# A change to a kernel

A Trainium2 kernel in Tile. Each change is traced through the code before it is run; then its result is given, and at the end why.

## The inputs

From the reference program:

~~~python
D_MODEL = 1024
BATCH = 1
SEQ = 1024
DEPTH = 1
N_META = 16
LEAD = 128
PAD = LEAD - N_META
EPS = 1e-6
GLA_HEADS = 4
GLA_DK = D_MODEL // 2
GLA_DV = D_MODEL
GLA_HK = GLA_DK // GLA_HEADS
GLA_HV = GLA_DV // GLA_HEADS
GLA_RANK = 16
GLA_NORMALIZER = 16.0
GLA_CHUNK = 64
SWA_HQ = 16
SWA_HKV = 2
SWA_HD = 64
SWA_GRP = SWA_HQ // SWA_HKV
SWA_WINDOW = 128
SWA_BLOCK = 128
SSD_DINNER = 2 * D_MODEL
SSD_HEADDIM = 64
SSD_HEADS = SSD_DINNER // SSD_HEADDIM
SSD_GROUPS = 4
SSD_HPG = SSD_HEADS // SSD_GROUPS
SSD_DSTATE = 128
SSD_CONV = 4
SSD_CHUNK = 128
SSD_XBC = SSD_DINNER + 2 * SSD_GROUPS * SSD_DSTATE
N_BRANCH = 3
D_FF = 4 * D_MODEL
IN_SIZES = (GLA_DK, GLA_DK, GLA_DV, GLA_DV, GLA_RANK,
            SWA_HQ * SWA_HD, SWA_HKV * SWA_HD, SWA_HKV * SWA_HD,
            SSD_DINNER, SSD_XBC, SSD_HEADS,
            N_BRANCH * D_MODEL)
N_IN = sum(IN_SIZES)
kernel_name = "hybrid_gla_swa_ssd_gated_merge"
_first_inputs = setup_inputs
~~~

The reference program's inputs, by name, type and shape:

~~~text
x: float32 [1, 1024, 1024]
meta_tokens: float32 [16, 1024]
norm_mix: float32 [1, 1024]
w_in: float32 [1, 1024, 12592]
b_gate: float32 [1, 3072]
gla_w_gate_up: float32 [1, 16, 512]
gla_b_gate_up: float32 [1, 512]
gla_norm: float32 [1, 256]
swa_sinks: float32 [1, 16]
ssd_conv_w: float32 [1, 4, 3072]
ssd_conv_b: float32 [1, 3072]
ssd_dt_bias: float32 [1, 32]
ssd_A_log: float32 [1, 32]
ssd_D: float32 [1, 32]
ssd_norm: float32 [1, 2048]
w_branch_gla: float32 [1, 1024, 1024]
w_branch_swa: float32 [1, 1024, 1024]
w_branch_ssd: float32 [1, 2048, 1024]
w_out: float32 [1, 1024, 1024]
norm_mlp: float32 [1, 1024]
w_mlp_in: float32 [1, 1024, 4096]
w_mlp_out: float32 [1, 4096, 1024]
final_norm: float32 [1024]
~~~

## The kernel

This version passes the check below. Parts that the changes do not touch are left out, as marked.

~~~python
from contextlib import ExitStack
import concourse.bass as bass
import concourse.tile as tile
from concourse import mybir
from concourse.masks import make_identity
from concourse._compat import with_exitstack
F32 = mybir.dt.float32
F32R = mybir.dt.float32r
U32 = mybir.dt.uint32
AF = mybir.ActivationFunctionType
ALU = mybir.AluOpType
PSUM = bass.MemoryType.PSUM
DRAM = bass.MemoryType.DRAM
P = 128
D = 1024
KD = D // P
SEQ = 1024
NM = 16
T = NM + SEQ
NT = SEQ // P
EPS = 1e-6
GQ, GK, GV, GR, GLR = 0, 512, 1024, 2048, 3072
SQ, SK, SV = 3088, 4112, 4240
MZ, MX, MDT, GATE = 4368, 6416, 9488, 9520
MB, MC = MX + 2048, MX + 2560
PIECES = ((0, 346), (346, 346), (692, 348))
CONV_PIECES = ((0, 346), (342, 350), (688, 352))
HALVES = ((NM, 512), (NM + 512, 512))
NEG = -1e38
ZA = 2
FG, FS, FE, FA = (1, 1, 1, 0), (1, 0, 1, 1), (1, 1, 1, 1), (0, 1)
HP = 600
def up(ap, axis, shape):
    return ap.unsqueeze(axis).broadcast_to(shape)
@with_exitstack
def hybrid_layer_kernel(ctx, tc, x, meta_tokens, norm_mix, w_in, b_gate, gla_w_gate_up, gla_b_gate_up,
                        gla_norm, swa_sinks, ssd_conv_w, ssd_conv_b, ssd_dt_bias, ssd_A_log, ssd_D, ssd_norm,
                        w_branch_gla, w_branch_swa, w_branch_ssd, w_out, norm_mlp, w_mlp_in, w_mlp_out,
                        final_norm, out):
    nc = tc.nc
    sub, add, mult, amax, amin = ALU.subtract, ALU.add, ALU.mult, ALU.max, ALU.min
    x2d = x[0]
    w_in2 = w_in[0]
    w_in_v = w_in2.rearrange("(k p) c -> p k c", p=P)
    out2d = out[0]
    const = ctx.enter_context(tc.tile_pool(name="const", bufs=1))
    wp = ctx.enter_context(tc.tile_pool(name="wp", bufs=2))
    dram = ctx.enter_context(tc.tile_pool(name="dram", bufs=1, space=DRAM))
    p1 = ctx.enter_context(ExitStack())
    acc = p1.enter_context(tc.tile_pool(name="acc", bufs=3, space=PSUM))
    sm = ctx.enter_context(tc.tile_pool(name="sm", bufs=4))
    def acc_tile():
        return acc.tile([P, 512], F32, tag="acc", name="acc_ps")
    def bank(pool, tag, bufs):
        return pool.tile([P, 512], F32, tag=tag, name=f"ps_{tag}", bufs=bufs)
    def bank_pool(name):
        return tc.tile_pool(name=name, bufs=1, space=PSUM, reuse_waits="tile")
    ident = const.tile([P, P], F32, name="ident")
    make_identity(nc, ident)
    mhalf = const.tile([P, 8], F32, name="mhalf")
    nc.gpsimd.memset(mhalf, -0.5)
    causal = const.tile([P, P], F32, name="causal")
    nc.gpsimd.memset(causal, 1.0)
    nc.gpsimd.affine_select(out=causal, in_=causal, pattern=[[1, P]], compare_op=ALU.is_ge, fill=0.0,
                            base=0, channel_multiplier=-1)
    causal_u = causal.bitcast(U32)
    def rstd_of(ss, n, name, rows=P, cols=1):
        ms = sm.tile([P, 8], F32, tag="ms", name="ms")
        nc.vector.tensor_scalar(ms[:rows, :cols], ss, 1.0 / n, EPS, op0=mult, op1=add)
        rs = sm.tile([P, 8], F32, tag="rs", name=name)
        nc.gpsimd.tensor_tensor(rs[:rows, :cols], ms[:rows, :cols], mhalf[:rows, :cols], ALU.pow)
        return rs[:rows, :cols]
    vec_src = ((norm_mlp, 8), (gla_norm, 2), (ssd_norm, 16), (b_gate, 24),
               (gla_b_gate_up, 4), (ssd_conv_b, 24))
    NV = sum(n for _, n in vec_src)
    vecs = const.tile([P, NV], F32, name="vecs")
    cw = const.tile([P, 4, 24], F32, name="cw")
# ... lines 78 to 82 left out
    def vec(nm, i):
        return vecs[:, offs[nm] + i:offs[nm] + i + 1]
    ogla = [dram.tile([P, SEQ], F32, name=f"ogla{i}") for i in range(8)]
    oswa = [dram.tile([256, SEQ], F32, name=f"oswa{i}") for i in range(4)]
    ossd = [dram.tile([512, SEQ], F32, name=f"ossd{g}") for g in range(4)]
    gated = [dram.tile([P, SEQ], F32, name=f"gate{i}") for i in range(24)]
    zd = [dram.tile([SEQ, 512], F32, name=f"zd{i}") for i in range(4)]
    acs_d = dram.tile([32, SEQ], F32, name="acs_d")
    dec_d = dram.tile([32, NT], F32, name="dec_d")
    def w_split(loads, cols, scales=None):
        raw = wp.tile([P, 2048], F32, tag="raw", name="w_raw")
        loads(raw)
        hi = wp.tile([P, 2048], F32R, tag="whi", name="w_hi")
        lo = wp.tile([P, 2048], F32R, tag="wlo", name="w_lo")
        if scales is not None:
            n = cols // len(scales)
            for i, sc in enumerate(scales):
                c = slice(i * n, (i + 1) * n)
                nc.scalar.activation(hi[:, c], raw[:, c], AF.Copy, scale=sc)
                nc.vector.scalar_tensor_tensor(out=lo[:, c], in0=raw[:, c], scalar=sc, in1=hi[:, c].bitcast(F32),
                                               op0=mult, op1=sub)
            return hi, lo
        h = cols // 2
        for c in (slice(0, h), slice(h, cols)):
            nc.scalar.copy(hi[:, c], raw[:, c])
            nc.vector.tensor_tensor(lo[:, c], raw[:, c], hi[:, c].bitcast(F32), sub)
        return hi, lo
    def w_cols(view, ranges, scales=None):
        tot = sum(n for _, n in ranges)
        def loads(raw):
            rv = raw[:, :KD * tot].rearrange("p (k c) -> p k c", k=KD)
            o = 0
            for c, n in ranges:
                nc.sync.dma_start(rv[:, :, o:o + n], view[:, :, c:c + n])
                o += n
        hi, lo = w_split(loads, KD * tot, scales)
        return (hi[:, :KD * tot].rearrange("p (k c) -> p k c", k=KD),
                lo[:, :KD * tot].rearrange("p (k c) -> p k c", k=KD))
    def mm3(ps, pairs):
        n = len(pairs)
        for i, (lh, ll, rh, rl) in enumerate(pairs):
            nc.tensor.matmul(ps, lhsT=lh, rhs=rh, start=(i == 0), stop=False)
            nc.tensor.matmul(ps, lhsT=lh, rhs=rl, start=False, stop=False)
            nc.tensor.matmul(ps, lhsT=ll, rhs=rh, start=False, stop=(i == n - 1))
    def evac_split(hi, lo, ps, scale):
        nc.scalar.activation(hi, ps, AF.Copy, scale=scale)
        nc.vector.scalar_tensor_tensor(out=lo, in0=ps, scalar=scale, in1=hi.bitcast(F32), op0=mult, op1=sub)
    with p1:
        hp = p1.enter_context(tc.tile_pool(name="hp", bufs=1, side="right"))
        fp = p1.enter_context(tc.tile_pool(name="fp", bufs=2, side="right"))
        hh = [hp.tile([P, T], F32R, name=f"hh{k}") for k in range(KD)]
        hl = [hp.tile([P, T], F32R, name=f"hl{k}") for k in range(KD)]
        def fm(w, off, width, pieces, evac):
            whi, wlo = w
            for c0, n in pieces:
                ps = acc_tile()
                mm3(ps[:width, :n], [(whi[:, k, off:off + width], wlo[:, k, off:off + width],
                                      hh[k][:, c0:c0 + n], hl[k][:, c0:c0 + n]) for k in range(KD)])
                evac(ps[:width, :n], c0, n)
        def tm(w, off, width, c0, n):
            whi, wlo = w
            ps = acc_tile()
            o = ps[:n, :width]
            for k in range(KD):
                h_h, h_l = hh[k][:, c0:c0 + n], hl[k][:, c0:c0 + n]
                nc.tensor.matmul(o, lhsT=h_h, rhs=whi[:, k, off:off + width], start=(k == 0), stop=False)
                nc.tensor.matmul(o, lhsT=h_h, rhs=wlo[:, k, off:off + width], start=False, stop=False)
                nc.tensor.matmul(o, lhsT=h_l, rhs=whi[:, k, off:off + width], start=False, stop=(k == KD - 1))
            return o
        def zw(g, i):
            return w_cols(w_in_v, ((MZ + g * 512 + i * 256, 256),))
        def zgen(g):
            for i in range(2):
                w = w_first if g == 0 and i == 0 else zw(g, i)
                for t in range(NT):
                    st = fp.tile([P, 256], F32, tag="zs", name="zst")
                    nc.scalar.activation(st, tm(w, 0, 256, NM + t * P, P), AF.Silu)
                    nc.scalar.dma_start(zd[g][t * P:(t + 1) * P, i * 256:(i + 1) * 256], st)
                    yield
        def ggen():
            for i in range(12):
                w = w_cols(w_in_v, ((GATE + i * 256, 256),))
                for j in range(2):
                    for piece in HALVES:
                        def ev(ps, c0, n, ct=2 * i + j):
                            st = fp.tile([P, 512], F32, tag="gs", name="gst")
                            nc.scalar.activation(st, ps, AF.Identity, bias=vec("bgate", ct))
                            nc.scalar.dma_start(gated[ct][:, c0 - NM:c0 - NM + n], st)
                        fm(w, j * P, P, (piece,), ev)
                yield
        zfillers = [zgen(g) for g in range(4)]
        gfiller = ggen()
        def run(it, n):
            for _ in range(n):
                if next(it, 0) == 0:
                    return
        def zfill(n, g=0):
            run(zfillers[g], n)
        def fill(n):
            run(gfiller, n)
        with tc.tile_pool(name="n1", bufs=9, reuse_waits="tile") as n1, bank_pool("bn1") as bk:
            def load_rows(src, rows):
                xt = n1.tile([P, D], F32, tag="xt", name="xt")
                nc.sync.dma_start(xt[:rows], src)
                return xt
            def norm_rows(xt, rows):
                h = n1.tile([P, D], F32, tag="h", name="h", bufs=6)
                ss = sm.tile([P, 1], F32, tag="ss", name="ss")
                nc.scalar.activation(h[:rows], xt[:rows], AF.Square, accum_out=ss[:rows])
                rs = rstd_of(ss[:rows], D, "rs1", rows)
                nc.vector.tensor_scalar(h[:rows], xt[:rows], rs, None, op0=mult)
                return h
            def group(t0, t1):
                hs = [norm_rows(xts[t], P) for t in range(t0, t1)]
                c0, n = NM + t0 * P, (t1 - t0) * P
                for k in range(KD):
                    ps = bank(bk, "a", 5)
                    for i, h in enumerate(hs):
                        nc.tensor.transpose(out=ps[:, i * P:(i + 1) * P], in_=h[:, k * P:(k + 1) * P],
                                            identity=ident)
                    evac_split(hh[k][:, c0:c0 + n], hl[k][:, c0:c0 + n], ps[:, :n], nmix[:, k:k + 1])
            xts = [load_rows(x2d[:P, :], P)]
            rows8 = n1.tile([8, P], F32, name="nrows", bufs=1)
            nc.sync.dma_start(rows8, norm_mix[0].rearrange("(k p) -> k p", p=P))
            w_first = zw(0, 0)
            xts += [load_rows(x2d[t * P:(t + 1) * P, :], P) for t in range(1, 4)]
            nmix = n1.tile([P, 8], F32, name="nmix", bufs=1)
            ps = bank(bk, "a", 5)
            nc.tensor.transpose(out=ps[:, :8], in_=rows8, identity=ident[:8, :8])
            nc.vector.tensor_copy(nmix, ps[:, :8])
            group(0, 1)
            rows = n1.tile([P, P], F32, name="vrows", bufs=1)
            r0 = 0
            for src, n in vec_src:
                nc.sync.dma_start(rows[r0:r0 + n, :], src[0].rearrange("(k p) -> k p", p=P))
                r0 += n
            ps = bank(bk, "a", 5)
            nc.tensor.transpose(out=ps[:, :NV], in_=rows[:NV, :], identity=ident[:NV, :NV])
            nc.vector.tensor_copy(vecs, ps[:, :NV])
            rows2 = n1.tile([P, P], F32, name="vrows2", bufs=1)
            nc.sync.dma_start(rows2[:96, :], ssd_conv_w[0].rearrange("j (k p) -> (j k) p", p=P))
            ps = bank(bk, "a", 5)
            nc.tensor.transpose(out=ps[:, :96], in_=rows2[:96, :], identity=ident[:96, :96])
            nc.vector.tensor_copy(cw.rearrange("p j k -> p (j k)"), ps[:, :96])
            group(1, 4)
            zfill(4)
            xts += [load_rows(x2d[t * P:(t + 1) * P, :], P) for t in range(4, NT)]
            group(4, 8)
            hm = norm_rows(load_rows(meta_tokens, NM), NM)
            for k in range(KD):
                ps = bank(bk, "a", 5)
                nc.tensor.transpose(out=ps[:, :NM], in_=hm[:NM, k * P:(k + 1) * P], identity=ident[:NM, :NM])
                evac_split(hh[k][:, :NM], hl[k][:, :NM], ps[:, :NM], nmix[:, k:k + 1])
            zfill(ZA)
        def gla():
            gc = es.enter_context(tc.tile_pool(name="gc", bufs=1, reuse_waits="tile"))
            gp = es.enter_context(tc.tile_pool(name="gp", bufs=1, reuse_waits="tile"))
            bk = es.enter_context(bank_pool("bgla"))
            wup = gc.tile([16, 512], F32, name="wup")
            nc.scalar.dma_start(wup, gla_w_gate_up[0])
            reset = gc.tile([P, T], F32, name="reset")
            nc.gpsimd.memset(reset, 1.0)
            nc.gpsimd.memset(reset[:, 0:1], 0.0)
            nc.gpsimd.memset(reset[:, NM:].rearrange("p (c t) -> p c t", t=64)[:, :, 0:1], 0.0)
            ats = []
            for i in range(3):
                a = gc.tile([P, P], F32, name=f"at{i}")
                nc.gpsimd.memset(a, 0.0)
                ats.append(a)
            for h in range(4):
                z = gp.tile([P, T], F32, tag="z", name="z")
                az = gp.tile([P, T], F32, tag="az", name="az")
                for c0, n in PIECES:
# ... lines 256 to 259 left out
                    nc.vector.tensor_scalar(z[:, c0:c0 + n], ps[:, :n], vec("bgk", h), 0.0, op0=add, op1=amin)
                nc.scalar.activation(az, az, AF.Exp, scale=-1.0)
                nc.scalar.activation(az, az, AF.Ln, bias=1.0)
                nc.vector.tensor_tensor(z, z, az, sub)
                G = gp.tile([P, T], F32, tag="G", name="G")
# ... lines 265 to 271 left out
                eg = gp.tile([P, SEQ], F32, tag="az", name="eg")
                nc.scalar.activation(eg, G[:, NM:], AF.Exp, scale=s16)
                kst = gp.tile([P, 8, 2, 64], F32, tag="kst", name="kst")
                kx = gp.tile([P, 8, 2, 64], F32, tag="kx", name="kx")
                ka = gp.tile([P, 8, 64], F32, tag="ka", name="ka")
                km = gp.tile([P, NM], F32, tag="km", name="km")
# ... lines 278 to 280 left out
                nc.vector.tensor_scalar(km, G[:, 0:NM], G[:, NM - 1:NM], -1.0, op0=sub, op1=mult)
                nc.scalar.activation(kx[:, :, 0, :], kx[:, :, 0, :], AF.Exp, scale=s16)
                nc.scalar.activation(kx[:, :, 1, :], Go, AF.Exp, scale=-s16)
                nc.scalar.activation(ka, Ge, AF.Exp, scale=-s16)
                nc.scalar.activation(kst, kst, AF.Exp, scale=s16)
                nc.scalar.activation(km, km, AF.Exp, scale=s16)
                egr = eg.rearrange("p (a b t) -> p a b t", b=2, t=64)
                dab = gp.tile([P, 8], F32, tag="dab", name="dab")
# ... lines 289 to 291 left out
                vm = gp.tile([NM, 256], F32, tag="vm", name="vm")
                nc.scalar.copy(vm, tm(wv, 0, 256, 0, NM))
                for t in range(NT):
                    vtt = gp.tile([P, 256], F32, tag="vt", name="vt", bufs=8)
                    nc.scalar.copy(vtt, tm(wv, 0, 256, NM + t * P, P))
                    vt.append(vtt)
                wr = w_cols(w_in_v, ((GR + h * 256, 256),))
                rt = []
                for t in range(NT):
                    rtt = gp.tile([P, 256], F32, tag="rt", name="rt", bufs=8)
                    nc.scalar.activation(rtt, tm(wr, 0, 256, NM + t * P, P), AF.Silu)
                    rt.append(rtt)
                wqk = w_cols(w_in_v, ((GK + h * P, P), (GQ + h * P, P)))
                kT = gp.tile([P, T], F32, tag="z", name="kT")
                def ek(ps, c0, n):
                    nc.scalar.copy(kT[:, c0:c0 + n], ps)
# ... lines 308 to 313 left out
                qd = gp.tile([P, SEQ], F32, tag="qd", name="qd")
                def eq(ps, c0, n):
                    nc.vector.scalar_tensor_tensor(out=qd[:, c0 - NM:c0 - NM + n], in0=ps, scalar=float(P) ** -0.5,
                                                   in1=eg[:, c0 - NM:c0 - NM + n], op0=mult, op1=mult)
                fm(wqk, P, P, HALVES, eq)
                qdr = qd.rearrange("p (a b t) -> p a b t", b=2, t=64)
                qx = gp.tile([P, 8, 2, 64], F32, tag="qx", name="qx")
                nc.gpsimd.tensor_copy(qx[:, :, 0, :], qdr[:, :, 0, :])
                nc.vector.tensor_tensor(qx[:, :, 1, :], qdr[:, :, 1, :], up(egr[:, :, 0, 63], 2, s8), mult)
                ktm = gp.tile([P, 8, P], F32, tag="ktm", name="ktm")
# ... lines 324 to 329 left out
                kmt = gp.tile([NM, P], F32, tag="kmt", name="kmt")
# ... lines 331 to 338 left out
                S = gp.tile([P, 256], F32, tag="S", name="S", bufs=2)
                nc.vector.tensor_copy(S, ps[:, :256])
                ogs = []
                for p in range(8):
# ... lines 343 to 355 left out
                    if p < 7:
                        psS = bank(bk, "S", 1)
                        nc.tensor.matmul(psS[:, :256], lhsT=ktm[:, p, :], rhs=vt[p], start=True, stop=True)
                        S2 = gp.tile([P, 256], F32, tag="S", name="S", bufs=2)
                        nc.vector.scalar_tensor_tensor(out=S2, in0=S, scalar=dab[:, p:p + 1], in1=psS[:, :256],
                                                       op0=mult, op1=add)
                        S = S2
                    og = gp.tile([P, 256], F32, tag="og", name="og", bufs=5)
                    ss = sm.tile([P, 1], F32, tag="ss", name="gss")
                    nc.scalar.activation(og, o, AF.Square, accum_out=ss)
                    rs = rstd_of(ss, 256, "grs")
                    nc.vector.scalar_tensor_tensor(out=og, in0=o, scalar=rs, in1=rt[p], op0=mult, op1=mult)
                    ogs.append(og)
                    if p % 4 == 3:
                        for c in range(2):
# ... lines 371 to 374 left out
                            st = gp.tile([P, 512], F32, tag="st", name="gst", bufs=2)
                            nc.scalar.activation(st, ps, AF.Copy, scale=vec("ngla", c))
                            nc.scalar.dma_start(ogla[2 * h + c][:, (p - 3) * P:(p + 1) * P], st)
                hpr.__exit__(None, None, None)
        def swa():
            sc = es.enter_context(tc.tile_pool(name="sc", bufs=1, reuse_waits="tile"))
            sp = es.enter_context(tc.tile_pool(name="sp", bufs=2, reuse_waits="tile"))
            bk = es.enter_context(bank_pool("bswa"))
            sinks = sc.tile([P, 16], F32, name="sinks")
            nc.scalar.dma_start(sinks, swa_sinks[0].partition_broadcast(P))
            m1 = sc.tile([P, 256], F32, name="m1")
            m0 = sc.tile([P, 144], F32, name="m0")
            nc.gpsimd.memset(m1, 0.0)
            nc.gpsimd.memset(m0, 0.0)
            def sel(ap, n, base, cm, step):
                nc.gpsimd.affine_select(out=ap, in_=ap, pattern=[[step, n]], compare_op=ALU.is_ge, fill=NEG,
                                        base=base, channel_multiplier=cm)
            sel(m1[:, 0:P], P, -1, -1, 1)
# ... lines 393 to 396 left out
            kT = sp.tile([P, T], F32, tag="pe", name="skT")
            vT = sp.tile([P, T], F32, tag="pe", name="svT")
# ... lines 399 to 401 left out
            for s in range(2):
                src, oth = slice(64 * s, 64 * s + 64), slice(64 - 64 * s, 128 - 64 * s)
                kh = sc.tile([P, T], F32R, name=f"kh{s}")
                kl = sc.tile([P, T], F32R, name=f"kl{s}")
# ... lines 406 to 408 left out
                nc.vector.tensor_tensor(kl[oth], kT[src], kh[src].bitcast(F32), sub)
                kk.append((kh, kl))
            vv = [sc.tile([P, NT, P], F32R, name=f"vv{s}") for s in range(2)]
            vvm = [sc.tile([NM, P], F32R, name=f"vvm{s}") for s in range(2)]
            def vsplit(dst, ps, s):
                nc.scalar.copy(dst[..., 0:64], ps[..., 64 * s:64 * s + 64])
                nc.vector.tensor_tensor(dst[..., 64:128], ps[..., 64 * s:64 * s + 64], dst[..., 0:64].bitcast(F32), sub)
# ... lines 416 to 427 left out
            for s in range(2):
                kh, kl = kk[s]
                for jg in range(2):
                    h0 = 8 * s + 4 * jg
                    w = w_cols(w_in_v, ((SQ + h0 * 64, 256),))
                    qq = [sp.tile([P, SEQ], F32R, tag="qq", name="qq", bufs=6) for _ in range(4)]
                    for j in range(2):
                        def ev(ps, c0, n, j=j):
                            c = slice(c0 - NM, c0 - NM + n)
                            q0, q1 = qq[2 * j][:, c], qq[2 * j + 1][:, c]
                            nc.scalar.activation(q0[0:64], ps[0:64], AF.Copy, scale=0.125)
                            nc.scalar.activation(q1[64:128], ps[64:128], AF.Copy, scale=0.125)
                            nc.vector.scalar_tensor_tensor(out=q0[64:128], in0=ps[0:64], scalar=0.125,
                                                           in1=q0[0:64].bitcast(F32), op0=mult, op1=sub)
                            nc.vector.scalar_tensor_tensor(out=q1[0:64], in0=ps[64:128], scalar=0.125,
                                                           in1=q1[64:128].bitcast(F32), op0=mult, op1=sub)
                        fm(w, j * P, P, HALVES, ev)
                    fill(FS[2 * s + jg])
                    for b in range(NT):
                      with tc.high_priority(offset=HP):
                        swa_block(sp, bk, sinks, m0, m1, kh, kl, vv[s], vvm[s], qq, h0, b)
        def swa_block(sp, bk, sinks, m0, m1, kh, kl, vv, vvm, qq, h0, b):
            if b == 0:
                kc, nk, msk, parts = 0, NM + P, m0, ((0, NM, vvm), (NM, P, vv[:, 0, :]))
            else:
                kc, nk, msk = NM + (b - 1) * P, 2 * P, m1
                parts = ((0, P, vv[:, b - 1, :]), (P, P, vv[:, b, :]))
            pe = sp.tile([P, 4, 256], F32, tag="pe", name="pe")
            mxs = sp.tile([P, 4], F32, tag="mxs", name="mxs")
            zs = sp.tile([P, 4], F32, tag="zs", name="zs")
            for jj in range(2):
# ... lines 459 to 463 left out
                for i in range(2):
                    j = 2 * jj + i
                    nc.vector.tensor_tensor_reduce(
                        out=pe[:, j, :nk], in0=ps[:, i * 256:i * 256 + nk], in1=msk, scale=1.0,
                        scalar=sinks[:, h0 + j:h0 + j + 1], op0=add, op1=amax, accum_out=mxs[:, j:j + 1])
            es_ = sp.tile([P, 4], F32, tag="es", name="es")
# ... lines 470 to 476 left out
            nc.vector.reciprocal(zs, zs)
            nc.gpsimd.tensor_tensor(pe[:, :, :nk], pe[:, :, :nk], up(zs, 2, [P, 4, nk]), mult)
            pso = bank(bk, "o", 1)
            for ip, (k0, n, v) in enumerate(parts):
# ... lines 481 to 483 left out
                pT = sp.tile([P, 2, 512], F32R, tag="pT", name="pT", bufs=3)
                nc.scalar.copy(pT[:n, 0, :], pst[:n])
                nc.vector.tensor_tensor(pT[:n, 1, :], pst[:n], pT[:n, 0, :].bitcast(F32), sub)
                for u in range(2):
                    nc.tensor.matmul(pso, lhsT=v, rhs=pT[:n, u, :], start=(ip == 0 and u == 0),
                                     stop=(ip == 1 and u == 1))
            t = sp.tile([64, 512], F32, tag="ot", name="ot")
            nc.scalar.copy(t, pso[64:128])
            nc.vector.tensor_tensor(t, pso[0:64], t, add)
            nc.sync.dma_start(oswa[h0 // 4].rearrange("(h d) t -> d h t", d=64)[:, :, b * P:(b + 1) * P],
                              t.rearrange("d (h t) -> d h t", h=4))
        def ssd(g):
            CH = 512
            zfill(1000, g)
            BF = ep.tile([P, T], F32, tag="BF", name="BF")
            CF = ep.tile([P, T], F32, tag="CF", name="CF")
            BT = ep.tile([P, NT + 1, P], F32, tag="BT", name="BT")
            xT = ep.tile([P, NT + 1, CH], F32, tag="xT", name="xT")
            def conv(w, off, ct, dst):
                def ev(ps, c0, n):
                    lead = 4 if c0 else 0
                    d0, m = c0 + lead, n - lead
                    nc.scalar.activation(dst[:, d0:d0 + m], ps[:, lead:], AF.Identity, scale=cw[:, 3, ct:ct + 1],
                                         bias=vec("cb", ct))
                    for j in range(2, -1, -1):
                        sh = 3 - j
                        o = 0 if lead else sh
                        d = dst[:, d0 + o:d0 + m]
                        nc.vector.scalar_tensor_tensor(out=d, in0=ps[:, lead + o - sh:n - sh], scalar=cw[:, j, ct:ct + 1],
                                                       in1=d, op0=mult, op1=add)
                    nc.scalar.activation(dst[:, d0:d0 + m], dst[:, d0:d0 + m], AF.Silu)
                fm(w, off, P, CONV_PIECES, ev)
            def to_tm(src, dst, c0):
                ps = bank(bk, "tr", 2)
                nc.tensor.transpose(out=ps[:NM, :P], in_=src[:, 0:NM], identity=ident)
                nc.vector.tensor_copy(dst[:NM, NT, c0:c0 + P], ps[:NM, :P])
                for b in range(2):
                    ps = bank(bk, "tr", 2)
                    for i in range(4):
                        t = 4 * b + i
                        nc.tensor.transpose(out=ps[:, i * P:(i + 1) * P], in_=src[:, NM + t * P:NM + (t + 1) * P],
                                            identity=ident)
                    nc.scalar.copy(dst[:, 4 * b:4 * b + 4, c0:c0 + P], ps.rearrange("p (a t) -> p a t", a=4))
            for i in range(2):
                w = w_cols(w_in_v, ((MX + g * CH + i * 256, 256),))
                for j in range(2):
                    xF = ep.tile([P, T], F32, tag="xF", name="xF", bufs=2)
# ... lines 531 to 537 left out
            def r3(ap):
                return ap.rearrange("p (h c) -> p h c", h=8)
            def tcol(t, a, rows=P):
                return up(tms[:rows, t, a * 32 + 8 * g:a * 32 + 8 * g + 8], 2, [rows, 8, 64])
            cb = ep.tile([P, NT, P], F32, tag="cb", name="cb")
            for b in range(2):
                ps = bank(bk, "tr", 2)
                for i in range(4):
                    cs = slice(NM + (4 * b + i) * P, NM + (4 * b + i + 1) * P)
                    nc.tensor.matmul(ps[:, i * P:(i + 1) * P], lhsT=BF[:, cs], rhs=CF[:, cs], start=True, stop=True)
                nc.vector.tensor_tensor(cb[:, 4 * b:4 * b + 4, :], ps.rearrange("p (a t) -> p a t", a=4),
                                        up(causal, 1, [P, 4, P]), mult)
            xe = ep.tile([P, CH], F32, tag="xe", name="xe", bufs=2)
            nc.vector.tensor_tensor(r3(xe[:NM]), r3(xT[:NM, NT, :]), tcol(NT, 3, NM), mult)
            ps = bank(bk, "y", 3)
            nc.tensor.matmul(ps, lhsT=BT[:NM, NT, :], rhs=xe[:NM], start=True, stop=True)
            S = ep.tile([P, CH], F32, tag="S", name="S", bufs=2)
            nc.vector.tensor_copy(S, ps)
            fill(FE[g])
            with tc.high_priority(offset=HP):
                for c in range(NT):
                    cs = slice(NM + c * P, NM + (c + 1) * P)
                    ab = ep.tile([P, 8, P], F32, tag="ab", name="ab", bufs=2)
                    nc.sync.dma_start(ab, acs_d[8 * g:8 * g + 8, c * P:(c + 1) * P].partition_broadcast(P))
                    zt = ep.tile([P, CH], F32, tag="zt", name="zt", bufs=2)
                    nc.sync.dma_start(zt, zd[g][c * P:(c + 1) * P, :])
                    nc.gpsimd.tensor_tensor(ab, ab, up(tms[:, c, 32 + 8 * g:40 + 8 * g], 2, [P, 8, P]), sub)
                    nc.vector.tensor_scalar(ab, ab, 0.0, None, op0=amin)
                    nc.scalar.activation(ab, ab, AF.Exp)
                    nc.vector.tensor_tensor(ab, ab, up(cb[:, c, :], 1, [P, 8, P]), mult)
                    xd = ep.tile([P, CH], F32, tag="xd", name="xd", bufs=2)
# ... lines 569 to 575 left out
                    y = ep.tile([P, CH], F32, tag="y", name="y", bufs=2)
                    nc.gpsimd.tensor_tensor(r3(y), r3(xT[:, c, :]), up(db[:, 8 * g:8 * g + 8], 2, s3), mult)
                    t2 = ep.tile([P, CH], F32, tag="t2", name="t2", bufs=1)
                    nc.vector.tensor_tensor(r3(t2), r3(psY), tcol(c, 2), mult)
                    nc.vector.tensor_tensor(y, y, psD, add)
                    nc.vector.tensor_tensor(y, y, t2, add)
                    if c < NT - 1:
                        xe = ep.tile([P, CH], F32, tag="xe", name="xe", bufs=2)
                        nc.gpsimd.tensor_tensor(r3(xe), r3(xT[:, c, :]), tcol(c, 3), mult)
                        psS = bank(bk, "y", 3)
                        nc.tensor.matmul(psS, lhsT=BT[:, c, :], rhs=xe, start=True, stop=True)
                        S2 = ep.tile([P, CH], F32, tag="S", name="S", bufs=2)
                        nc.gpsimd.tensor_tensor(r3(S2), r3(S), up(decb[:, 8 * g:8 * g + 8, c], 2, s3), mult)
                        nc.vector.tensor_tensor(S2, S2, psS, add)
                        S = S2
                    nc.vector.tensor_tensor(y, y, zt, mult)
                    ss = sm.tile([P, 1], F32, tag="ss", name="yss")
                    nc.scalar.activation(zt, y, AF.Square, accum_out=ss)
                    rs = rstd_of(ss, CH, "yrs")
                    nc.scalar.activation(y, y, AF.Copy, scale=rs)
                    ps = bank(bk, "tr", 2)
                    for i in range(4):
                        nc.tensor.transpose(out=ps[:, i * P:(i + 1) * P], in_=y[:, i * P:(i + 1) * P], identity=ident)
                    st = ep.tile([P, CH], F32, tag="st", name="yst", bufs=2)
# ... lines 600 to 603 left out
        lrT = es.enter_context(tc.tile_pool(name="gl", bufs=1)).tile([16, T], F32, name="lrT")
        tms = hp.tile([P, NT + 1, P], F32, name="tms")
        with tc.tile_pool(name="dtp", bufs=1, reuse_waits="tile") as dp, bank_pool("bdt") as bk:
            def loads(raw):
                rv = raw[:, :KD * 64].rearrange("p (k c) -> p k c", k=KD)
                nc.gpsimd.memset(rv[:, :, 16:32], 0.0)
                nc.sync.dma_start(rv[:, :, 0:16], w_in_v[:, :, GLR:GLR + 16])
                nc.sync.dma_start(rv[:, :, 32:64], w_in_v[:, :, MDT:MDT + 32])
            hi, lo = w_split(loads, KD * 64)
            w = (hi[:, :KD * 64].rearrange("p (k c) -> p k c", k=KD), lo[:, :KD * 64].rearrange("p (k c) -> p k c", k=KD))
            dtb = dp.tile([64, 1], F32, name="dtb")
            nc.scalar.dma_start(dtb[32:64, :], ssd_dt_bias[0].unsqueeze(1))
            an = dp.tile([64, 1], F32, name="an")
            nc.scalar.dma_start(an[32:64, :], ssd_A_log[0].unsqueeze(1))
            r = slice(32, 64)
            nc.scalar.activation(an[r], an[r], AF.Exp)
            nc.vector.tensor_scalar(an[r], an[r], -1.0, None, op0=mult)
            e = dp.tile([64, T], F32, name="dte")
            dt = dp.tile([64, T], F32, name="dt")
            def ev(ps, c0, n):
                nc.scalar.copy(lrT[:, c0:c0 + n], ps[0:16])
                nc.scalar.activation(e[r, c0:c0 + n], ps[r], AF.Abs, bias=dtb[r])
                nc.vector.tensor_scalar(dt[r, c0:c0 + n], ps[r], dtb[r], 0.0, op0=add, op1=amax)
            fm(w, 0, 64, PIECES, ev)
            wv_ = dp.tile([64, T], F32, name="dtw")
            ln = dp.tile([64, T], F32, name="dtl")
            nc.scalar.activation(e[r], e[r], AF.Exp, scale=-1.0)
            nc.vector.tensor_scalar(wv_[r], e[r], 1.0, None, op0=add)
            nc.scalar.activation(ln[r], wv_[r], AF.Ln)
# ... lines 633 to 638 left out
            stk = dp.tile([P, T], F32, name="stk")
            nc.vector.tensor_scalar(ln[r], dt[r], an[r], None, op0=mult)
            rst = dp.tile([64, T], F32, name="rst")
            nc.gpsimd.memset(rst[r], 1.0)
            nc.gpsimd.memset(rst[r, 0:1], 0.0)
            nc.gpsimd.memset(rst[r, NM:].rearrange("p (c t) -> p c t", t=P)[:, :, 0:1], 0.0)
            nc.vector.tensor_tensor_scan(out=stk[r], data0=rst[r], data1=ln[r], initial=0.0, op0=mult, op1=add)
            nc.scalar.copy(stk[0:32], dt[r])
            nc.scalar.activation(stk[64:96], stk[r], AF.Exp)
            sr = stk[r, NM:].rearrange("p (c t) -> p c t", t=P)
            nc.vector.tensor_tensor(wv_[r, NM:].rearrange("p (c t) -> p c t", t=P),
                                    sr[:, :, P - 1:P].broadcast_to([32, NT, P]), sr, sub)
            nc.vector.tensor_scalar(wv_[r, 0:NM], stk[r, 0:NM], stk[r, NM - 1:NM], -1.0, op0=sub, op1=mult)
            nc.scalar.activation(wv_[r], wv_[r], AF.Exp)
            nc.vector.tensor_tensor(stk[96:128], dt[r], wv_[r], mult)
            for t in range(NT + 1):
                ps = bank(bk, "tr", 4)
                c0, n = (NM + t * P, P) if t < NT else (0, NM)
                nc.tensor.transpose(out=ps[:n, :P], in_=stk[:, c0:c0 + n], identity=ident)
                nc.vector.tensor_copy(tms[:n, t, :], ps[:n, :P])
            nc.sync.dma_start(acs_d, stk[r, NM:])
            nc.sync.dma_start(dec_d.unsqueeze(2), stk[64:96, NM:].rearrange("p (c t) -> p c t", t=P)[:, :, P - 1:P])
        zfill(1000)
        decb = hp.tile([P, 32, NT], F32, name="decb")
        nc.sync.dma_start(decb, dec_d.partition_broadcast(P))
        db = hp.tile([P, 32], F32, name="db")
        nc.scalar.dma_start(db, ssd_D[0].partition_broadcast(P))
# ... lines 666 to 671 left out
        with tc.tile_pool(name="ep", bufs=1, reuse_waits="tile") as ep, bank_pool("bssd") as bk:
# ... lines 673 to 675 left out
        o01 = wp.tile([P, 2048], F32, tag="raw", name="o01")
        for k in range(2):
            nc.sync.dma_start(o01[:, k * SEQ:(k + 1) * SEQ], ogla[k])
    with ExitStack() as p2:
        tp = p2.enter_context(tc.tile_pool(name="tp", bufs=2, reuse_waits="tile"))
        op = p2.enter_context(tc.tile_pool(name="op", bufs=24, reuse_waits="tile"))
        mp = p2.enter_context(tc.tile_pool(name="mp", bufs=8, reuse_waits="tile"))
        pp = p2.enter_context(tc.tile_pool(name="pp", bufs=8, space=PSUM, reuse_waits="tile"))
        def ps_tile():
            return pp.tile([P, 512], F32, tag="pp", name="pp_ps")
        def hl_tile():
            return op.tile([P, 2, 512], F32R, tag="o", name="o")
        merged = [mp.tile([P, SEQ], F32, tag="m", name=f"mg{i}") for i in range(8)]
        def mm6(ps, w, j, xs, k, n):
            for t, st, sp_ in ((0, True, False), (1, False, True)):
                lh = w[t][:, k, j * P:(j + 1) * P]
                for b in range(2):
                    nc.tensor.matmul(ps[b], lhsT=lh, rhs=xs[b][:, 0, :], start=(st and k == 0),
                                     stop=(sp_ and k == n - 1))
                    if t == 0:
                        nc.tensor.matmul(ps[b], lhsT=lh, rhs=xs[b][:, 1, :], start=False, stop=False)
        def branch(src, br, wv, first, scales=None):
            o = []
            for k in range(KD):
                row = []
                if first and k < 2:
                    raw = o01[:, k * SEQ:(k + 1) * SEQ]
                else:
                    raw = tp.tile([P, SEQ], F32, tag="h2", name="o_raw", bufs=4)
                    nc.sync.dma_start(raw, src[k])
                for b in range(2):
                    t = hl_tile()
                    rb = raw[:, b * 512:(b + 1) * 512]
                    nc.scalar.copy(t[:, 0, :], rb)
                    nc.vector.tensor_tensor(t[:, 1, :], rb, t[:, 0, :].bitcast(F32), sub)
                    row.append(t)
                o.append(row)
            for i in range(4):
                w = w_cols(wv, ((i * 256, 256),), scales)
# ... lines 715 to 718 left out
                for j in range(2):
                    ct = 2 * i + j
                    for b in range(2):
                        g = tp.tile([P, 512], F32, tag="g", name="g", bufs=4)
                        nc.sync.dma_start(g, gated[8 * br + ct][:, b * 512:(b + 1) * 512])
                        nc.scalar.activation(g, g, AF.Sigmoid)
                        m = merged[ct][:, b * 512:(b + 1) * 512]
                        if first:
                            nc.vector.tensor_tensor(m, pss[j][b], g, mult)
                        else:
                            nc.vector.tensor_tensor(g, pss[j][b], g, mult)
                            nc.gpsimd.tensor_tensor(m, m, g, add)
        def kview(w):
            return w.rearrange("(k p) c -> p k c", p=P)
# ... lines 733 to 738 left out
        for b in range(2):
            for k in range(KD):
# ... lines 741 to 743 left out
                nc.vector.tensor_tensor(t[:, 1, :], m, t[:, 0, :].bitcast(F32), sub)
                mh.append(t)
        x2 = []
        for t in range(NT):
            xt = mp.tile([P, D], F32, tag="m", name=f"x2_{t}")
            nc.sync.dma_start(xt, x2d[t * P:(t + 1) * P, :])
            x2.append(xt)
        fnb = tp.tile([P, D], F32, name="fnb", bufs=1)
        nc.sync.dma_start(fnb, final_norm.partition_broadcast(P))
        def tm2(ps, lhs, rhs):
            n = len(lhs)
            for i in range(n):
                x, (rh, rl) = lhs[i], rhs[i]
                nc.tensor.matmul(ps, lhsT=x[:, 0], rhs=rh, start=(i == 0), stop=False)
                nc.tensor.matmul(ps, lhsT=x[:, 0], rhs=rl, start=False, stop=False)
                nc.tensor.matmul(ps, lhsT=x[:, 1], rhs=rh, start=False, stop=(i == n - 1))
        wout_v = kview(w_out[0])
        def wout(i, w, b):
            for t in range(4 * b, 4 * b + 4):
                ps = ps_tile()
                ts = slice((t % 4) * P, (t % 4 + 1) * P)
                tm2(ps[:, :256], [mh[8 * b + k][:, :, ts] for k in range(KD)],
                    [(w[0][:, k, :], w[1][:, k, :]) for k in range(KD)])
                xs = x2[t][:, i * 256:(i + 1) * 256]
                nc.vector.tensor_tensor(xs, ps[:, :256], xs, add)
        def row_rstd(t, sq):
            ss = sm.tile([P, 1], F32, tag="ss", name="ss2")
            nc.scalar.activation(sq, x2[t], AF.Square, accum_out=ss)
            return rstd_of(ss, D, "rs2")
        def norm2(b):
            hs = []
            for t in range(4 * b, 4 * b + 4):
                h = tp.tile([P, D], F32, tag="h2", name="h2", bufs=4)
                rs = row_rstd(t, h)
                nc.vector.tensor_scalar(h, x2[t], rs, None, op0=mult)
                hs.append(h)
            return hs
        def h2_split(hs):
            for k in range(KD):
                ps = ps_tile()
                for t in range(4):
                    nc.tensor.transpose(out=ps[:, t * P:(t + 1) * P], in_=hs[t][:, k * P:(k + 1) * P], identity=ident)
                t = hl_tile()
                evac_split(t[:, 0, :], t[:, 1, :], ps, vec("nmlp", k))
                h2.append(t)
        h2 = []
        for i in range(2):
# ... lines 791 to 801 left out
        NB = 16
        for blk in range(NB):
            w = w_cols(wmi_v, ((blk * 256, 256),))
            hid = {}
            for b in range(2):
                if blk == 0 and b == 1:
                    h2_split(norm2(1))
                for j in range(2):
# ... lines 810 to 812 left out
                    rl = tp.tile([P, 512], F32, tag="g", name="rl", bufs=4)
# ... lines 814 to 818 left out
                    hid[2 * j + b] = t
            def loads(raw, blk=blk):
                nc.sync.dma_start(raw.rearrange("p (k c) -> p k c", k=2), kview(w_mlp_out[0][blk * 256:(blk + 1) * 256, :]))
            wo = w_split(loads, 2048)
            for t in range(NT):
                b, ts = t // 4, slice((t % 4) * P, (t % 4 + 1) * P)
                for n in range(2):
                    ps = ps_tile()
                    tm2(ps, [hid[2 * j + b][:, :, ts] for j in range(2)],
                        [(wo[0][:, j * D + n * 512:j * D + (n + 1) * 512], wo[1][:, j * D + n * 512:j * D + (n + 1) * 512])
                         for j in range(2)])
                    c = slice(n * 512, (n + 1) * 512)
                    xs = x2[t][:, c]
                    nc.vector.tensor_tensor(xs, ps, xs, add)
                    if blk == NB - 1:
                        if n == 0:
                            y = tp.tile([P, D], F32, tag="h2", name="yout", bufs=4)
                            sq = sm.tile([P, 2], F32, tag="sq", name="sq")
                        nc.scalar.activation(y[:, c], xs, AF.Square, accum_out=sq[:, n:n + 1])
                if blk == NB - 1:
                    ss = sm.tile([P, 1], F32, tag="ss", name="ss3")
                    nc.vector.tensor_tensor(ss, sq[:, 0:1], sq[:, 1:2], add)
                    rs = rstd_of(ss, D, "rs3")
                    for n in range(2):
                        c = slice(n * 512, (n + 1) * 512)
                        nc.vector.scalar_tensor_tensor(out=y[:, c], in0=x2[t][:, c], scalar=rs, in1=fnb[:, c],
                                                       op0=mult, op1=mult)
                        nc.sync.dma_start(out2d[t * P:(t + 1) * P, c], y[:, c])
_INS = ['x', 'meta_tokens', 'norm_mix', 'w_in', 'b_gate', 'gla_w_gate_up', 'gla_b_gate_up', 'gla_norm',
        'swa_sinks', 'ssd_conv_w', 'ssd_conv_b', 'ssd_dt_bias', 'ssd_A_log', 'ssd_D', 'ssd_norm',
        'w_branch_gla', 'w_branch_swa', 'w_branch_ssd', 'w_out', 'norm_mlp', 'w_mlp_in', 'w_mlp_out',
        'final_norm']
_OUTS = [((1, 1024, 1024), 'float32')]
def kernel(**inputs):
    import numpy as _np
    import concourse.bacc as _bacc
    import concourse.tile as _tile
    from concourse import mybir as _mybir
    from concourse.bass_utils import run_bass_kernel_spmd as _run
    nc = _bacc.Bacc("TRN2", target_bir_lowering=False, num_devices=1)
    arrays, args = {}, []
    for name in _INS:
        a = _np.ascontiguousarray(inputs[name])
        arrays[f"in_{name}_dram"] = a
        args.append(nc.dram_tensor(f"in_{name}_dram", a.shape, _mybir.dt.from_np(a.dtype), kind="ExternalInput").ap())
    for i, (shape, dtype) in enumerate(_OUTS):
        dt = _mybir.dt.from_np(_np.dtype(dtype))
        args.append(nc.dram_tensor(f"out_{i}_dram", shape, dt, kind="ExternalOutput").ap())
    with _tile.TileContext(nc, schedule_with_timeline_sim=True) as tc:
        hybrid_layer_kernel(tc, *args)
    r = _run(nc, [arrays], core_ids=[0])
# ... lines 870 to 872 left out
~~~

## The check

Each version is built for the chip and then run in the instruction-level simulator with its race detector on. The run must end, and the outputs must be finite and agree with the reference within bounds. A version can fail by a data race, a semaphore race, a deadlock, NaN or inf, wrong values, a read of memory that it has not written, or a refusal by the build. The simulator fills memory that was never written with NaN and refuses most reads of bytes that still belong to an earlier tile. Tile gives a tile its slot at its first write; tiles of one tag take their slots in the order in which the code first writes them, while other ready work may be reordered; a deadlock over slots is found when the kernel is built.

## Change 1, to the kernel above

~~~diff
--- before.py
+++ after.py
@@ -153,7 +153,7 @@
             return w_cols(w_in_v, ((MZ + g * 512 + i * 256, 256),))
         def zgen(g):
             for i in range(2):
-                w = w_first if g == 0 and i == 0 else zw(g, i)
+                w = w_z0[i] if g == 0 else zw(g, i)
                 for t in range(NT):
                     st = fp.tile([P, 256], F32, tag="zs", name="zst")
                     nc.scalar.activation(st, tm(w, 0, 256, NM + t * P, P), AF.Silu)
@@ -204,7 +204,7 @@
             xts = [load_rows(x2d[:P, :], P)]
             rows8 = n1.tile([8, P], F32, name="nrows", bufs=1)
             nc.sync.dma_start(rows8, norm_mix[0].rearrange("(k p) -> k p", p=P))
-            w_first = zw(0, 0)
+            w_z0 = [zw(0, 0)]
             xts += [load_rows(x2d[t * P:(t + 1) * P, :], P) for t in range(1, 4)]
             nmix = n1.tile([P, 8], F32, name="nmix", bufs=1)
             ps = bank(bk, "a", 5)
@@ -226,6 +226,7 @@
             nc.vector.tensor_copy(cw.rearrange("p j k -> p (j k)"), ps[:, :96])
             group(1, 4)
             zfill(4)
+            w_z0.append(zw(0, 1))
             xts += [load_rows(x2d[t * P:(t + 1) * P, :], P) for t in range(4, NT)]
             group(4, 8)
             hm = norm_rows(load_rows(meta_tokens, NM), NM)
@@ -839,11 +840,20 @@
                     ss = sm.tile([P, 1], F32, tag="ss", name="ss3")
                     nc.vector.tensor_tensor(ss, sq[:, 0:1], sq[:, 1:2], add)
                     rs = rstd_of(ss, D, "rs3")
-                    for n in range(2):
-                        c = slice(n * 512, (n + 1) * 512)
-                        nc.vector.scalar_tensor_tensor(out=y[:, c], in0=x2[t][:, c], scalar=rs, in1=fnb[:, c],
-                                                       op0=mult, op1=mult)
-                        nc.sync.dma_start(out2d[t * P:(t + 1) * P, c], y[:, c])
+                    if t < NT - 3:
+                        nc.scalar.activation(y, x2[t], AF.Copy, scale=rs)
+                        nc.gpsimd.tensor_tensor(y, y, fnb, mult)
+                        nc.sync.dma_start(out2d[t * P:(t + 1) * P, :], y)
+                    else:
+                        for n in range(2):
+                            c = slice(n * 512, (n + 1) * 512)
+                            if t == NT - 2:
+                                nc.scalar.activation(y[:, c], x2[t][:, c], AF.Copy, scale=rs)
+                                nc.vector.tensor_tensor(y[:, c], y[:, c], fnb[:, c], mult)
+                            else:
+                                nc.vector.scalar_tensor_tensor(out=y[:, c], in0=x2[t][:, c], scalar=rs, in1=fnb[:, c],
+                                                           op0=mult, op1=mult)
+                            nc.sync.dma_start(out2d[t * P:(t + 1) * P, c], y[:, c])
 _INS = ['x', 'meta_tokens', 'norm_mix', 'w_in', 'b_gate', 'gla_w_gate_up', 'gla_b_gate_up', 'gla_norm',
         'swa_sinks', 'ssd_conv_w', 'ssd_conv_b', 'ssd_dt_bias', 'ssd_A_log', 'ssd_D', 'ssd_norm',
         'w_branch_gla', 'w_branch_swa', 'w_branch_ssd', 'w_out', 'norm_mlp', 'w_mlp_in', 'w_mlp_out',
~~~

### Trace

1. The diff, hunk by hunk.
 - `zgen`: the weight pair for g == 0 comes from `w_z0[i]`; for g > 0 still from `zw(g, i)`. Touches the hi and lo tiles of pool `wp`.
 - Load section: `w_first = zw(0, 0)` becomes `w_z0 = [zw(0, 0)]`. Same tiles, new name.
 - After `zfill(4)`: `w_z0.append(zw(0, 1))`. One more set of tags `raw`, `whi`, `wlo` is written here instead of later inside the generator.
 - Tail of the MLP: for t < 5 a ScalarE copy with scale, a GpSimd multiply and one DMA of [128, 1024]; for t == 6 two halves by ScalarE then VectorE; for t == 5 and t == 7 the old fused instruction per half. Touches `y` (tag `h2`), `x2[t]`, `fnb`, `rs`, `out2d`.

2. The tail first, since it stands alone. Is each operand legal? `nc.gpsimd.tensor_tensor(y, y, fnb, mult)` has three SBUF operands of [128, 1024] float32, no PSUM. `nc.scalar.activation(y, x2[t], AF.Copy, scale=rs)` takes `rs`, a [128, 1] slice from `sm`, as the per-partition scale, as the SSD code does with `scale=rs`. `y` holds junk from the two Square passes, and every column is overwritten: whole row for t = 0..4, columns 0..511 and 512..1023 for t = 5, 6, 7. All eight rows reach `out2d`. In value, (x2·rs)·fnb is the same product as before in the same association. The in-place multiply reads and writes equal addresses, and Tile tracks the ScalarE to GpSimd to DMA dependencies. Nothing wrong is found here.

3. The name `w_z0`. `zgen` is a generator closure, and its body first runs at `zfill(4)`, after `w_z0 = [zw(0, 0)]`. Index 1 is read only when i becomes 1. That needs eight yields at i = 0; `zfill(4)` gives four, so the append precedes the first read of `w_z0[1]`. The lookup closes.

4. Generator position by hand. `zfill(4)` runs t = 0, 1, 2, 3 of i = 0. `zfill(ZA)` with `ZA = 2` runs t = 4 and 5. The generator is then suspended after t = 5, so `tm(w, ...)` for t = 6 and 7 with `w_z0[0]` and all eight trips with `w_z0[1]` are still to come. The next printed call on generator 0 is `zfill(1000)`, after the `dtp` block.

5. Slots of `wp`. The pool has `bufs=2`, and `w_split` takes `tag="raw"`, `tag="whi"`, `tag="wlo"`, so each tag has two slots.
 - First set, `zw(0, 0)`: `whi` and `wlo` slot 0. Readers: tm for t = 0..7.
 - Second set, now `zw(0, 1)`: slot 1. Its width is 8 × 256 = 2048 columns, full tile. Readers: tm for eight trips, all inside `zfill(1000)`.
 - Third set: `hi, lo = w_split(loads, KD * 64)` in the `dtp` block. It needs a free `whi` slot and a free `wlo` slot.
 A raw slot is no difficulty: raw slot 0 is free once its own split has been read out.

6. Question: can the third set get its slot? A tile's release depends on all its accessors. Slot 0 frees after tm t = 7 of i = 0; slot 1 after the eight trips of i = 1. Both sets of readers stand in the code after the `dtp` block, in `zfill(1000)`. By itself that need not block, since ready work may be reordered: the t = 6 and 7 matmuls need only `hh` and `hl` columns that are written by `group(4, 8)` and the held weights. Could they be moved ahead?

7. The other tag on that path is `acc`. `tm` begins with `ps = acc_tile()`, tag `acc`, three banks, and `fm(w, 0, 64, PIECES, ev)` in the `dtp` block takes three `acc` tiles of the same tag, one per piece (346, 346, 348 columns). Tiles of one tag are first written in code order. The `acc` order around here is: tm t = 4, tm t = 5, the three `fm` pieces of `dtp`, then tm t = 6, tm t = 7. So tm t = 6 cannot first write its bank before the `fm` pieces have first written theirs.

8. The cycle. The first matmul of the first `fm` piece reads `hi` of the third set. That `hi` waits for a `whi` slot. The slot waits for tm t = 7 (slot 0) or for the later i = 1 trips (slot 1). Those wait, through the order of `acc`, for the `fm` pieces. No side can move. The tag `zs` with two buffers gives no way out either, since its tiles are behind the same matmuls.

9. Check against the version before. There the second set was the `dtp` weights, in slot 1; its `fm` ran, and `zfill(1000)` then ran t = 6 and 7 from slot 0 and only afterwards called `zw(0, 1)`, which took a slot freed by finished readers. Only one weight set was suspended across `dtp`, so two slots sufficed. The change suspends two sets, which uses up both.

10. Could an unseen line drain the generator earlier? The text from `zfill(ZA)` to the `dtp` split is printed apart from bodies of functions not yet called and the four lines 600 to 603, which close `ssd` and must also supply `es`; they cannot be judged further. Lines 633 to 638 come after `fm`, so they are too late to help. `ZA` is unchanged at 2.

11. Weighing. The tail rewrite and the renaming hold. The prefetch `w_z0.append(zw(0, 1))` fills the second slot of `whi` and `wlo` while the first is still needed by t = 6 and 7, and the next request for these tags stands ahead of the only releasing readers. The order within tags `whi` and `acc` fixes this on every schedule, so the build should find a deadlock over slots before any value is computed.

Verdict before the run: it deadlocks (chance of passing: 4 in 100).

### Result

The version deadlocked.

~~~text
DeadlockException: Deadlock detected!
Tile w_raw_1380 (needed by I-1381, InstDMACopy from kernel.py::116) is waiting for a slot of tag 'raw' of pool 'wp' (bufs=2); all of that tag's slots are held by w_raw_1129, w_raw_631.
Tile w_hi_635 (needed by I-637, InstTensorCopy from kernel.py::107) is waiting for a slot of tag 'whi' of pool 'wp' (bufs=2); all of that tag's slots are held by w_hi_161, w_hi_418.
If the tiles on a line above must be live at the same time, raise bufs= for their tag or give some of them another tag.
  line 877, in kernel: with _tile.TileContext(nc, schedule_with_timeline_sim=True) as tc:
~~~

## Trying a fix

Steps 5 to 8 found it: `w_hi_635` is the `dtp` set's `whi`, and its holders `w_hi_161` and `w_hi_418` are `zw(0, 0)` and `zw(0, 1)`. A repair must place trips 6 and 7 before `dtp`; `ZA = 4` does so and keeps the prefetch.

~~~diff
--- before.py
+++ after.py
@@ -28,5 +28,5 @@
 HALVES = ((NM, 512), (NM + 512, 512))
 NEG = -1e38
-ZA = 2
+ZA = 4
 FG, FS, FE, FA = (1, 1, 1, 0), (1, 0, 1, 1), (1, 1, 1, 1), (0, 1)
 HP = 600
~~~

`zfill(4)` and `zfill(ZA)` now make exactly eight trips, so every reader of `w_z0[0]` precedes the `dtp` request and releases one `whi` and one `wlo` slot. `w_z0[1]` holds the other until `zfill(1000)`, and no later set is needed before then. The extra trips read columns written by `group(4, 8)`. No tile or buffer count grows. A use of `ZA` in a left-out line or a fault in the rewritten tail is the remaining risk, and it looks small. Chance of passing: 92 in 100.

The patched version passed the check.

The run confirms that eight trips before the `dtp` request let the build finish and the values agree; the patched version was not run on a chip. The patch cures the fault for the check and keeps all four hunks of the change. It gives up trips 6 and 7 as work left for after `dtp`. The rewritten tail was not tested alone. "A repair must place trips 6 and 7 before `dtp`" is too strong: calling `zw(0, 1)` after `dtp`, or giving these tiles a third buffer or other tags where memory allows, would also remove the wait; none of these was tried. "no later set is needed before then" is inexact: the `dtp` set is needed, and takes the freed slot.

## Why change 1 failed

The deciding rule is the stated one: tiles of one tag are first written in code order, which holds for `acc` as for `whi`; the slot counts come from the code. Before the change, with the same `ZA = 2`, `zw(0, 1)` was called only after the `dtp` block, so one suspended set and the `dtp` set fitted two slots.

On a chip. The build stops while the instructions are being ordered, so no program exists and nothing reaches a chip.

The trace in hindsight. Steps 5 to 8 decided it, and they hold. The message settles the doubt of step 6, whether reordering could free a slot. Its `raw` line likely shows the same blockage further down: `w_raw_631` is the `dtp` raw tile, unread because its split waits. Step 5 had rightly cleared `raw` as a first cause. Step 10 leaned on left-out lines for the source of `es`, without effect on the finding. The tail rewrite cleared in step 2 also stands in the patched version, which passed.

To carry over. When a weight load is moved ahead of a suspended generator's remaining trips, count the sets of that tag still awaiting readers at the next request, and check whether anything, such as another tag's first-write order, holds those readers behind it.
